# A change to a kernel

A Trainium2 kernel in raw Bass. Each change is traced through the code before it is run; then its result is given, and at the end why.

## The inputs

From the reference program:

~~~python
D_MODEL = 1024
BATCH = 1
SEQ = 256
DEPTH = 2
N_MEM = 256
EPS = 1e-6
Q_BLOCK = 128
FFN_DIM = 2816
A_HEADS = 4
A_Q_LORA = 384
A_KV_LORA = 256
A_NOPE = 128
A_ROPE = 64
A_V = 128
ROPE_BASE = 10000.0
B_HEADS = 4
B_HEAD_DIM = 128
B_WIDTH = B_HEADS * B_HEAD_DIM
B_CONV = 4
B_CHUNK = 128
C_HEADS = 8
C_Q_LORA = 384
C_KV_LORA = 256
C_NOPE = 128
C_V = 128
IDX_HEADS = 8
IDX_DIM = 64
TOPK_MAX = 256
X_HEADS = 4
X_HEAD_DIM = 128
AB_IN = A_Q_LORA + A_KV_LORA + A_ROPE + 3 * B_WIDTH
AB_SPLITS = (A_Q_LORA, A_Q_LORA + A_KV_LORA, A_Q_LORA + A_KV_LORA + A_ROPE,
             A_Q_LORA + A_KV_LORA + A_ROPE + B_WIDTH, A_Q_LORA + A_KV_LORA + A_ROPE + 2 * B_WIDTH)
AB_MIX = A_HEADS * A_V + B_WIDTH
C_IN = C_Q_LORA + C_KV_LORA + IDX_HEADS * IDX_DIM + IDX_DIM + IDX_HEADS
C_SPLITS = (C_Q_LORA, C_Q_LORA + C_KV_LORA, C_Q_LORA + C_KV_LORA + IDX_HEADS * IDX_DIM,
            C_Q_LORA + C_KV_LORA + IDX_HEADS * IDX_DIM + IDX_DIM)
N_EVEN = (DEPTH + 1) // 2
~~~

The reference program's inputs, by name, type and shape:

~~~text
x: float32 [1, 256, 1024]
mem: float32 [1, 256, 1024]
positions: int32 [1, 256]
norm_g: float32 [2, 8, 1024]
mem_norm_g: float32 [2, 1024]
ffn_w_gate: float32 [2, 2, 1024, 2816]
ffn_w_up: float32 [2, 2, 1024, 2816]
ffn_w_down: float32 [2, 2, 2816, 1024]
xa_wq: float32 [2, 1024, 512]
xa_wk: float32 [2, 1024, 512]
xa_wv: float32 [2, 1024, 512]
xa_wo: float32 [2, 512, 1024]
ab_w_in: float32 [1, 1024, 2240]
ab_w_out: float32 [1, 1024, 1024]
mla_cq_g: float32 [1, 384]
mla_ckv_g: float32 [1, 256]
mla_w_uq: float32 [1, 384, 768]
mla_w_ukv: float32 [1, 256, 1024]
ml_conv_w: float32 [1, 4, 512]
ml_conv_b: float32 [1, 512]
ml_wq: float32 [1, 4, 128, 128]
ml_wk: float32 [1, 4, 128, 128]
ml_w_gates: float32 [1, 1536, 8]
ml_b_gates: float32 [1, 8]
ml_gn_g: float32 [1, 512]
ml_skip: float32 [1, 512]
c_w_in: float32 [1, 1024, 1224]
c_w_out: float32 [1, 1024, 1024]
c_cq_g: float32 [1, 384]
c_ckv_g: float32 [1, 256]
c_w_uq: float32 [1, 384, 1024]
c_w_uk: float32 [1, 8, 256, 128]
c_w_uv: float32 [1, 8, 256, 128]
~~~

## The kernel

This version passes the check below. Parts that the changes do not touch are left out, as marked.

~~~python
import numpy as np
import concourse.bass as bass
from concourse import mybir
from contextlib import ExitStack
F32, F32R, I32 = mybir.dt.float32, mybir.dt.float32r, mybir.dt.int32
ALU, ACT, AX = mybir.AluOpType, mybir.ActivationFunctionType, mybir.AxisListType
P = 128
TOK, D, L = 256, 1024, 2
NT, KT = TOK // P, D // P
FF = 2816
PAIRS = FF // (2 * P)
EPS = 1e-6
HD = 128
ROPE, HALF = 64, 32
QL, KVL = 384, 256
# ... lines 16 to 24 left out
BANKS = 4
# ... lines 26 to 29 left out
def weight_chunks(A):
# ... lines 31 to 33 left out
    def add(name, *parts, split=True, down=False):
        out.append((name, parts, split, down))
    def fill(s):
        if s in FILL:
            n, l, i = FILL[s][1], int(FILL[s][2]), int(FILL[s][4])
            add(FILL[s], cols(A[f'xa_w{n}'][l], 256 * i, 256 * (i + 1)))
    def ffn(s):
# ... lines 41 to 43 left out
        def up(p):
            add(f"G{s}.{p}", cols(g, 2 * P * p, 2 * P * (p + 1)))
            add(f"U{s}.{p}", cols(u, 2 * P * p, 2 * P * (p + 1)))
        up(0)
        for p in range(PAIRS):
            if p + 1 < PAIRS:
                up(p + 1)
            add(f"D{s}.{p}", d[2 * P * p:2 * P * (p + 1)].rearrange("(k p) n -> p k n", p=P), down=True)
    def rows(name, w):
        for i in range(w.shape[0] // (2 * P)):
            add(f"{name}.{i}", w[2 * P * i:2 * P * (i + 1)].rearrange("(k p) n -> p k n", p=P), down=True)
    def cross(l, s):
        fill(s)
        for name in [f"xq{l}.0", f"xq{l}.1"] + XA_FILL[l]:
            i = int(name[4])
            add(name, cols(A[f'xa_w{name[1]}'][l], 256 * i, 256 * (i + 1)))
# ... lines 60 to 63 left out
    for name, c0, c1 in AB_COLS[:7]:
        add(name, cols(w, c0, c1))
    uq = [cols(A['mla_w_uq'][0], 384 * i, 384 * (i + 1)) for i in range(2)]
    add("ua", *uq, *(A[n][0].rearrange("h p n -> p h n") for n in ('ml_wq', 'ml_wk')), split=False)
    add("ub", cols(A['mla_w_ukv'][0], 0, 1024), split=False)
    for name, c0, c1 in AB_COLS[7:]:
        add(name, cols(w, c0, c1))
# ... lines 71 to 75 left out
    for name, *parts in C_COLS:
        add(name, *[cols(A['c_w_in'][0], c0, c1) for c0, c1 in parts])
# ... lines 78 to 80 left out
    add("ca", *uq, uk[0], split=False)
    add("cb", uk[1], *uv, split=False)
# ... lines 83 to 86 left out
AB_COLS = [("ab.0", 0, 256), ("ab.1", 256, 512), ("ab.2", 448, 704), ("xm.0", 704, 960), ("xm.1", 960, 1216),
# ... lines 88 to 90 left out
UNITS = [("mla", t, i) for t in range(NT) for i in range(2)]
# ... lines 92 to 103 left out
def bank_uses():
    out = []
    def fill(s):
        if s in FILL:
# ... lines 108 to 114 stand in the diff
        u = units_of(f"xa{l}")
        fill(s)
        xv = XA_FILL[l]
        out.extend([f"xq{l}.0", f"xq{l}.1", f"score{u[0]}", f"score{u[1]}", xv[0], f"score{u[2]}", f"pT{u[0]}"] +
# ... lines 119 to 123 left out
    names("ab.0 ab.1 ab.2 xm.0 xm.1 vm.0 vm.1 cqT.0 cqT.1 ckvT uqn.0 uqr.0 uqn.1 uqr.1 kT.0 kT.1 v.0 v.1 "
# ... lines 125 to 132 left out
    out.extend(SPARSE.format(*units_of("dsa")).split())
# ... lines 134 to 144 left out
FFNS = {0: 0, 3: 1, 4: 2, 7: 3}
RAW_INPUT = (0, 2, 3, 4, 5, 6, 7)
CROSSES = (2, 6)
LAST_USE = {"ua": "ktok", "ub": "v.1", "ca": "cuq.1.1", "cb": "cuv.1.1"}
# ... lines 149 to 151 left out
def build(nc, A, out):
    ctx = ExitStack()
    with ctx:
        def sb(name, shape, dt=F32):
            return ctx.enter_context(nc.sbuf_tensor(name, shape, dt))
        def sem(name):
            return ctx.enter_context(nc.semaphore(name))
        raw = sb("raw", [P, RAWS, CH])
        w_ring = sb("w_ring", [P, RING, 2, CH], F32R)
# ... lines 161 to 168 stand in the diff
        QT = sb("QT", [P, 8, TOK])
        KTs = sb("KTs", [P, 8, TOK])
        V = sb("V", [P, 2, NT, 512])
        XK = sb("XK", [P, 4, TOK])
        XV = sb("XV", [P, NT, 512])
        work = sb("work", [P, 3200])
# ... lines 175 to 207 left out
        U = len(UNITS)
        nmax = sb("nmax", [P, U, 2])
        esum = sb("esum", [P, U, 2])
        einv = sb("einv", [P, U, 2])
# ... lines 212 to 217 left out
        xn = QT[:, :, :].rearrange("p a b -> p (a b)").rearrange("p (t n) -> p t n", t=NT)
        stage = KTs[:, :, :].rearrange("p a b -> p (a b)").rearrange("p (t n) -> p t n", t=NT)
        Vf = V[:, :, :, :].rearrange("p a b c -> p (a b c)")
# ... lines 221 to 226 stand in the diff
        pT = work[:, 2048:3072].rearrange("p (a h k n) -> p a h k n", a=2, h=2, k=2)
        grow, prow = work[:, 2048:2048 + P], work[0:64, 2304:2304 + P]
        rin = work[:, 0:640].rearrange("p (t h n) -> p t h n", t=NT, h=5)
        rout = work[:, 640:1664].rearrange("p (t h n) -> p t h n", t=NT, h=8)
        rtmp = work[:, 1664:2304].rearrange("p (a t h n) -> p a t h n", a=2, t=NT, h=5)
# ... lines 232 to 235 left out
        rbc = latf[:, TOK:2 * TOK]
# ... lines 237 to 257 left out
        C = {c[0]: n for n, c in enumerate(chunks)}
        n_split, n_down, seen_s, seen_d = [], [], 0, 1
        for _, _, split, down in chunks:
            seen_s, seen_d = seen_s + split, seen_d + down
# ... lines 262 to 265 left out
        assert len(T) == len(tickets)
# ... lines 267 to 271 left out
        raw_full = [sem(f"raw_full{i}") for i in range(RAWS)]
        resident_full = {name: sem(f"resident_full_{name}") for name in LAST_USE}
        split_hi = sem("split_hi")
        split_lo = sem("split_lo")
# ... lines 276 to 281 stand in the diff
        square_done = [sem(f"square_done{t}") for t in range(NT)]
        rstd_done = [sem(f"rstd_done{t}") for t in range(NT)]
        xn_done = [sem(f"xn_done{t}") for t in range(NT)]
        y0_full, y1_half = sem("y0_full"), sem("y1_half")
# ... lines 286 to 311 left out
        og_done = sem("og_done")
        out_f, out_hi = sem("out_f"), sem("out_hi")
        ki_done, rel_done, rel_used = sem("ki_done"), sem("rel_done"), sem("rel_used")
        act_chain, dve_chain, pool_chain = sem("act_chain"), sem("dve_chain"), sem("pool_chain")
# ... lines 316 to 330 stand in the diff
        def full(name):
            n = T[name]
            return bank_full[n % BANKS], n // BANKS + 1
        def size(c):
# ... lines 335 to 337 left out
        for c, (_, parts, split, _) in enumerate(chunks):
            if split:
                count[(n_split[c] - 1) % RAWS] += 16 * len(parts)
            landings.append(count[(n_split[c] - 1) % RAWS] if split else 16 * len(parts))
        def raw_of(c):
            return (n_split[c] - 1) % RAWS
        def landed(c, i=0):
            name, _, split, _ = chunks[c]
            if not split:
                return resident_full[name], landings[c]
            return raw_full[raw_of(c)], landings[c] + 16 * (3 * TURN // RAWS) * i
        def used(c):
# ... lines 350 to 356 stand in the diff
            c = (s // 4 * 8 + 2 * (s % 4)) * KT + k
            return gcol[:, c:c + 1]
        CW, CB, GN, SK, CQ, CKV, CCQ, CCKV, MG = 0, 16, 20, 24, 28, 31, 33, 36, 38
        NP = MG + L * KT
        def mem_gain(name, k):
            c = MG + int(name[2]) * KT + k
# ... lines 363 to 367 left out
        def later(pair, step, i):
            return pair[0], pair[1] + step * i
        block = ctx.enter_context(nc.Block())
        @block.sync
        def _(sp):
# ... lines 373 to 375 left out
            def load_parameters():
# ... lines 377 to 384 left out
                assert r == NP
            def load(c, src=None, i=0):
                if n_split[c] > RAWS:
                    sp.wait_ge(split_lo, n_split[c] - RAWS + 3 * TURN * i)
                k, n = size(c)
                r = raw_of(c)
                dst = raw[:, r, 0:k * n].rearrange("p (k n) -> p k n", k=k)
                n0 = 0
                for part in (chunks[c][1] if src is None else [src]):
                    n1 = n0 + part.shape[2]
                    sp.dma_start(dst[:, :, n0:n1], part).then_inc(raw_full[r], 16)
# ... lines 396 to 404 left out
            def load_ffn(s):
                l, j = s // 4, (s % 4) // 2
                g, u, d = A['ffn_w_gate'][l, j], A['ffn_w_up'][l, j], A['ffn_w_down'][l, j]
                c0 = C[f"G{s}.0"]
                c1 = c0 + 2 + 3 * PEEL
# ... lines 410 to 414 left out
                with sp.Fori(0, TURNS) as i:
                    for q in range(TURN):
                        c, p = c1 + 3 * q, PEEL + q
                        up = [w[:, bass.ds(i * (TURN * 2 * P) + 2 * P * (p + 1), 2 * P)]
# ... lines 419 to 421 left out
                        load(c + 2, d[bass.ds(i * (TURN * 2 * P) + 2 * P * p, 2 * P), :]
                             .rearrange("(k p) n -> p k n", p=P), i)
                for c in range(c1 + 3 * TURN * TURNS, c0 + 3 * PAIRS):
                    load(c)
            c = 0
            while c < len(chunks):
                if chunks[c][0][0] == "G":
                    load_ffn(int(chunks[c][0][1:].split(".")[0]))
                    c += 3 * PAIRS
# ... lines 431 to 444 left out
        def _(pool):
# ... lines 446 to 450 left out
            def load_gain(s):
                row = A['norm_g'][s // 4, 2 * (s % 4) + 1:2 * (s % 4) + 2, :]
                pool.dma_start(gain_row[:, :], row.to_broadcast([P, D])).then_inc(gain_full, 16)
# ... lines 454 to 457 left out
            def rms(name, t):
# ... lines 459 to 461 left out
                f = 4.0 if post and sub in FFNS else float(HD) if name[:3] == "pre" and sub in CROSSES else 1.0
                eps = (eps_in[:, sub, t:t + 1] if post and sub in FFNS
                       else eps_in[:, 5, t:t + 1] if name in ("ccq", "cckv") else f * EPS)
                f /= NORM_WIDTH.get(name, D)
                if post:
                    pool.wait_ge(square_done[t], squares[name] - 1)
                    link(pool.tensor_scalar(part[:, n, t:t + 1], ss[:, n, t, 0:1], f, eps, ALU.mult, ALU.add))
                    eps = part[:, n, t:t + 1]
                pool.wait_ge(square_done[t], squares[name])
                link(pool.tensor_scalar(ms[:, n, t:t + 1], ss[:, n, t, post:post + 1], f, eps, ALU.mult, ALU.add))
                pool.tensor_tensor(rstd[:, n, t:t + 1], ms[:, n, t:t + 1], minus_half[:, 0:1], ALU.pow)\
                    .then_inc(rstd_done[t], 1)
                if name[:3] == "pre" and (sub in FFNS or sub == 5):
                    link(pool.tensor_scalar(eps_in[:, sub, t:t + 1], ms[:, n, t:t + 1],
                                            (4.0 if sub in FFNS else 1.0) * EPS, 0.0, ALU.mult, ALU.add))
# ... lines 477 to 480 left out
            with nc.allow_non_contiguous_dma(reason="256 positions, 96 gate rows"):
# ... lines 482 to 484 left out
            pool.dma_start(b_gates[:, :], A['ml_b_gates'].to_broadcast([P, 8])).then_inc(gates_load, 16)
# ... lines 486 to 523 left out
        def _(pe):
            order = iter(tickets)
            def take(name, i=0):
                n = T[name]
                if isinstance(i, int):
# ... lines 529 to 535 stand in the diff
            def ready(name):
                pe.wait_ge(*freed[name])
            def weights(c, i=0):
                k, n = size(c)
                pe.wait_ge(split_lo, n_split[c] + 3 * TURN * i)
                return [w[:, c % RING, 0:k * n].rearrange("p (k n) -> p k n", k=k) for w in (w_hi, w_lo)]
# ... lines 542 to 547 left out
            def input_ready(s, t, half):
                pe.wait_ge(input_done[t], 2 * s + half + 1)
            def feature_terms(o, hi, lo, a_hi, a_lo, j, gate=None):
                for k in range(KT):
                    if gate is not None and k % 4 == 0:
                        for t in range(NT):
                            input_ready(gate, t, k // 4)
                    wh, wl = hi[:, k, P * j:P * (j + 1)], lo[:, k, P * j:P * (j + 1)]
                    nc.tensor.matmul(o, wh, a_hi[:, k, :], start=(k == 0), stop=False)
                    nc.tensor.matmul(o, wh, a_lo[:, k, :], start=False, stop=False)
                    last = nc.tensor.matmul(o, wl, a_hi[:, k, :], start=False, stop=(k == KT - 1))
                return last
            def token_terms(o, hi, lo, a_hi, a_lo, t, gate=None):
                for k in range(KT):
                    if gate is not None and k % 4 == 0:
                        input_ready(gate, t, k // 4)
                    ah, al = a_hi[:, k, P * t:P * (t + 1)], a_lo[:, k, P * t:P * (t + 1)]
                    nc.tensor.matmul(o, ah, hi[:, k, :], start=(k == 0), stop=False)
                    nc.tensor.matmul(o, ah, lo[:, k, :], start=False, stop=False)
                    last = nc.tensor.matmul(o, al, hi[:, k, :], start=False, stop=(k == KT - 1))
                return last
            def feature_major(name, a_hi, a_lo, i=0, gate=None):
                hi, lo = weights(C[name], i)
                out_ = take(name, i)
                for j in range(2):
# ... lines 573 to 578 stand in the diff
                out_ = take(name)
                for t in range(NT):
                    last = token_terms(out_[:, 256 * t:256 * t + n], hi, lo, a_hi, a_lo, t)
                filled(name, last)
            def fill(s, half, out_=None):
# ... lines 584 to 586 left out
                if half == 0:
                    pe.wait_ge(mem_split, 4)
                    out_ = take(name)
                hi, lo = weights(C[name])
                terms = feature_terms if name[1] == "k" else token_terms
                last = terms(out_[:, TOK * half:TOK * (half + 1)], hi, lo, m_hi, m_lo, half)
                if half:
                    filled(name, last)
                return out_
            def begin(s, out_=None):
                if out_ is None:
                    out_ = fill(s, 0)
# ... lines 599 to 601 left out
                fill(s, 1, out_)
            def mixer_begin(s, names):
                out_ = fill(s, 0)
                if s not in RAW_INPUT:
                    input_transposes(s, 0)
                fill(s, 1, out_)
                outs = []
                for t in range(NT):
                    for n, name in enumerate(names):
                        if t == 0:
                            outs.append(take(name))
                        hi, lo = weights(C[name])
                        last = token_terms(outs[n][:, 256 * t:256 * (t + 1)], hi, lo, h_hi, h_lo, t,
                                           s if n == 0 else None)
                        if t:
                            filled(name, last)
                        elif n == 0:
                            input_transposes(s, 1)
            def down_half(c, t, half, a_hi, a_lo, first, final):
                hi, lo = weights(c)
                for k in range(2):
                    ah, al = a_hi[:, k, P * t:P * (t + 1)], a_lo[:, k, P * t:P * (t + 1)]
                    for a, w in ((ah, hi), (ah, lo), (al, hi)):
                        last = nc.tensor.matmul(
                            psum[:, 2 * t + half, :], a, w[:, k, 512 * half:512 * (half + 1)],
                            start=(first and k == 0 and a is ah and w is hi),
                            stop=(final and k == 1 and a is al))
                return last
            def down_tile(c, t, a_hi, a_lo, first, final, i=0):
                hi, lo = weights(c, i)
                for k in range(2):
                    ah, al = a_hi[:, k, P * t:P * (t + 1)], a_lo[:, k, P * t:P * (t + 1)]
                    for a, w in ((ah, hi), (ah, lo), (al, hi)):
                        for half in range(2):
                            last = nc.tensor.matmul(
                                psum[:, 2 * t + half, :], a, w[:, k, 512 * half:512 * (half + 1)],
                                start=(first and k == 0 and a is ah and w is hi),
                                stop=(final and k == 1 and a is al))
                return last
            def down(c, a_hi, a_lo, first, i=0):
                for t in range(NT):
                    last = down_tile(c, t, a_hi, a_lo, first, False, i)
                last.then_inc(down_done, 1)
# ... lines 645 to 651 left out
            def last_downs_1(pair, s, first=False):
                for half in range(2):
                    for n, (c, a_hi, a_lo) in enumerate(pair):
# ... lines 655 to 658 left out
                        if half:
                            last.then_inc(down_done, 1)
                        elif final:
                            last.then_inc(y1_half, 1)
            def transposes(name, tiles):
                out_ = take(name)
                for n, tile in enumerate(tiles):
                    last = nc.tensor.transpose(out_[:, P * n:P * (n + 1)], tile, ident[:, :])
                filled(name, last)
            def input_transposes(s, t):
# ... lines 669 to 675 left out
                for k in range(KT):
                    ins = nc.tensor.transpose(y[:, t, P * k:P * (k + 1)], src[:, t, P * k:P * (k + 1)], ident[:, :])
                    if (s, t, k) == (0, 0, 0):
                        ins.then_inc(down_done, 1)
                    if k % 4 == 3:
                        ins.then_inc(turned[t], 1)
            def ffn(s):
                base = FFNS[s] * PAIRS
# ... lines 684 to 693 stand in the diff
                        pe.wait_ge(par_done, 1)
                    down(C[f"D{s}.{p}"], g_hi[:, p % 2], g_lo[:, p % 2], p == 0, i)
                def row_factors():
                    for t in range(NT):
                        pe.wait_ge(rdiag_done, NT * FFNS[s] + t + 1)
# ... lines 699 to 705 left out
                def memory_transposes():
                    for t in range(NT):
                        pe.wait_ge(xn_done[t], 1)
                    for k in range(KT):
                        for t in range(NT):
                            a = TOK * (k % 2) + P * t
                            last = nc.tensor.transpose(psum[:, k // 2, a:a + P], stage[:, t, P * k:P * (k + 1)],
# ... lines 713 to 720 stand in the diff
                    triple(p)
                with pe.Fori(0, TURNS) as i:
                    for q in range(TURN):
# ... lines 724 to 733 stand in the diff
                last_downs_1(pair, s)
            def down_rows(name, i, first=False):
                down(C[f"{name}.{i}"], h_hi[:, 2 * i:2 * i + 2], h_lo[:, 2 * i:2 * i + 2], first)
            def last_rows(name, n):
                return [(C[f"{name}.{i}"], h_hi[:, 2 * i:2 * i + 2], h_lo[:, 2 * i:2 * i + 2]) for i in (n - 2, n - 1)]
            def scores(u):
                kind, t, pair = UNITS[u]
                name = f"score{u}"
                out_ = take(name)
                keys = XK if kind[:2] == "xa" else KTs
                n = P * key_tiles(u)
                for j in range(2):
                    h = 2 * pair + j
                    o = out_[:, TOK * j:TOK * j + n]
# ... lines 748 to 752 left out
                filled(name, last)
# ... lines 754 to 757 left out
            def values(u):
                kind, t, pair = UNITS[u]
                ready(f"pT{u}")
                out_ = take(f"pv{u}")
                n = key_tiles(u)
                for j in range(2):
                    h = 2 * pair + j
                    for k in range(n):
                        v = (XV[:, k, HD * h:HD * (h + 1)] if kind[:2] == "xa"
                             else V[:, h // 4, k, HD * (h % 4):HD * (h % 4 + 1)])
                        last = nc.tensor.matmul(out_[:, P * j:P * (j + 1)], v, pT[:, u % 2, j, k, :],
                                                start=(k == 0), stop=(k == n - 1))
                filled(f"pv{u}", last)
            def up(name, tiles, rows=P):
                out_ = take(name)
                for cols, terms in tiles:
                    for n, (a, b) in enumerate(terms):
                        last = nc.tensor.matmul(out_[0:rows, cols], a, b, start=(n == 0), stop=(n == len(terms) - 1))
                filled(name, last)
            def cross(l, s, out_=None):
                u0, u1, u2, u3 = units_of(f"xa{l}")
                begin(s, out_)
                feature_major(f"xq{l}.0", h_hi, h_lo, gate=s)
                feature_major(f"xq{l}.1", h_hi, h_lo)
# ... lines 782 to 810 left out
            out_ = take("gains")
            filled("gains", nc.tensor.transpose(out_[:, 0:P], grow[:, :], ident[:, :]))
            ffn(0)
            mixer_begin(1, ["ab.0", "ab.1"])
            token_major("ab.2", h_hi, h_lo)
            feature_major("xm.0", h_hi, h_lo)
            feature_major("xm.1", h_hi, h_lo)
            token_major("vm.0", h_hi, h_lo)
            token_major("vm.1", h_hi, h_lo)
# ... lines 820 to 826 left out
            for i in range(2):
                w = resident(f"uq.{i}")
                hw = HD + ROPE
                up(f"uqn.{i}", [(slice(TOK * j, TOK * (j + 1)),
# ... lines 831 to 833 left out
                up(f"uqr.{i}", [(slice(P * t, P * (t + 1)),
# ... lines 835 to 838 left out
            for i in range(2):
                up(f"kT.{i}", [(slice(TOK * j, TOK * (j + 1)),
# ... lines 841 to 843 left out
            for t in range(NT):
                up(f"v.{t}", [(slice(0, 512), [(tile(latT[:, 3 + k, :], t), v_w[:, k]) for k in range(2)])])
# ... lines 846 to 851 left out
            for i in range(2):
                up(f"mq.{i}", [(slice(TOK * j, TOK * (j + 1)), [(w[:, 2 * i + j, :], xcT[:, 2 * i + j, :])])
# ... lines 854 to 873 left out
            out_ = take("gates")
# ... lines 875 to 934 left out
            token_major("c.2", h_hi, h_lo)
            feature_major("qi.0", h_hi, h_lo)
            feature_major("qi.1", h_hi, h_lo)
# ... lines 938 to 947 left out
            def relevance(t, i):
                n = P * (t + 1)
                up(f"rel{t}.{i}", [(slice(TOK * j, TOK * j + n),
                                    [(qiT[:, i, P * t:P * (t + 1)], kiT[:, j, 0:n])]) for j in range(2)])
            def queries(p):
                w = resident(f"cuq.{p // 2}")
                up(f"cuq.{p // 2}.{p % 2}", [(slice(TOK * j, TOK * (j + 1)),
                                              [(w[:, k, HD * (2 * (p % 2) + j):HD * (2 * (p % 2) + j + 1)], latT[:, k, :])
                                               for k in range(3)]) for j in range(2)])
            def keys(p):
                w = resident(f"cuk_{p // 2}").rearrange("p (h k) n -> p h k n", h=4)
                up(f"cuk.{p}", [(slice(TOK * j, TOK * (j + 1)),
                                 [(w[:, 2 * (p % 2) + j, k, :], latT[:, 3 + k, :]) for k in range(2)])
                                for j in range(2)])
            def latent_values(i, t):
                w = resident(f"cuv_{i}").rearrange("p (h k) n -> p h k n", h=4)
                up(f"cuv.{i}.{t}", [(slice(0, 512), [(tile(latT[:, 3 + k, :], t), w[:, :, k, :]) for k in range(2)])])
# ... lines 965 to 974 left out
            def output_rows(i, t):
                ready(f"pv{us[4 * t + i]}")
                last = down_tile(C[f"co.{i}"], t, h_hi[:, 2 * i:2 * i + 2], h_lo[:, 2 * i:2 * i + 2], i == 0, i == 3)
                if t == 1:
                    last.then_inc(down_done, 1)
# ... lines 980 to 1039 left out
            assert next(order, None) is None
        @block.scalar
        def _(act):
# ... lines 1043 to 1048 left out
            def hi_half(c, i=0):
                k, n = size(c)
                act.wait_ge(*landed(c, i))
                name = chunks[c][0]
                if not isinstance(i, int) and name[0] == "G":
# ... lines 1054 to 1060 stand in the diff
                        ins = nc.scalar.activation(w_hi[:, c % RING, o], raw[:, raw_of(c), o], ACT.Copy,
                                                   scale=mem_gain(name, j))
                    ins.then_inc(split_hi, 1)
                    return
# ... lines 1065 to 1071 left out
            def evacuate(name, dst, src=None, func=ACT.Copy, scale=1.0):
                act.wait_ge(*full(name))
                nc.scalar.activation(dst, bank(name) if src is None else src, func, scale=scale)\
# ... lines 1075 to 1082 left out
            def input_hi(s, t, halves=(0, 1)):
                for k in [4 * half + j for half in halves for j in range(4)]:
                    if k % 4 == 0:
                        act.wait_ge(turned[t], 2 * s + k // 4 + 1)
                    ins = nc.scalar.activation(h_hi[:, k, P * t:P * (t + 1)], y[:, t, P * k:P * (k + 1)], ACT.Copy,
# ... lines 1088 to 1090 left out
            def square_half(s, last, t, half):
# ... lines 1092 to 1095 left out
                else:
                    act.wait_ge(down_done, n_down[last])
# ... lines 1098 to 1139 left out
            def ffn(s):
                c0, base = C[f"G{s}.0"], FFNS[s] * PAIRS
                def silu(p, i=0):
                    act.wait_ge(scaled_done, base + p + 1 + TURN * i)
                    nc.scalar.activation(sg[:, p % 2, :], gs[:, p % 2, :], ACT.Silu).then_inc(silu_done, 1)
                def act_hi(p, i=0):
                    act.wait_ge(gu_done, base + p + 1 + TURN * i)
                    nc.scalar.activation(g_hi[:, p % 2].rearrange("p a n -> p (a n)"), gu[:, p % 2, :], ACT.Copy)\
# ... lines 1148 to 1163 left out
                act.wait_ge(rbc_full, FFNS[s] + 1)
                nc.scalar.activation(rbc, psum[:, 0, 0:TOK], ACT.Copy).then_inc(rbc_done, 1)
# ... lines 1166 to 1169 left out
                for p in range(PEEL):
                    triple(p)
                with act.Fori(0, TURNS) as i:
                    for q in range(TURN):
                        triple(PEEL + q, i)
                p = PAIRS - 1
                triple(p - 1)
                nxt[0] = c0 + 3 * PAIRS - 1
                silu(p)
                split_to(c0 + 3 * PAIRS)
# ... lines 1180 to 1203 left out
            def output_hi(u):
                kind, t, pair = UNITS[u]
                act.wait_ge(*full(f"pv{u}"))
# ... lines 1207 to 1262 left out
            for i, (name, c0, c1) in enumerate(AB_COLS[:3]):
                split_to(C[name] + 2)
                lo, hi = 256 * i, min(c1, QL + KVL)
                src = bank(name).rearrange("p (t n) -> p t n", t=NT)
                act.wait_ge(*full(name))
# ... lines 1268 to 1271 left out
            act.wait_ge(*freed["ab.1"])
            for t in range(NT):
                square("cq", t, lat[:, t, 0:QL])
            act.wait_ge(*freed["ab.2"])
# ... lines 1276 to 1285 left out
            for name, k in (("cqT.0", 0), ("cqT.1", 2), ("ckvT", 3)):
                n = 1 if name == "cqT.1" else 2
                act.wait_ge(*full(name))
# ... lines 1289 to 1295 left out
            for i in range(2):
                evacuate(f"uqn.{i}", QT[:, 2 * i:2 * i + 2, :].rearrange("p h n -> p (h n)"))
                act.wait_ge(*full(f"uqr.{i}"))
# ... lines 1299 to 1350 left out
            for i in range(2):
                act.wait_ge(*full(f"qc.{i}"))
# ... lines 1353 to 1382 left out
            for name, k in (("ccqT.0", 0), ("ccqT.1", 2), ("cckvT", 3)):
                n = 1 if name == "ccqT.1" else 2
                act.wait_ge(*full(name))
# ... lines 1386 to 1456 left out
        def mlstm_and_mla(dve, link, split_to, row_max, normalise, output_lo):
# ... lines 1458 to 1469 left out
            dve.wait_ge(*full("gates"))
# ... lines 1471 to 1483 left out
            dve.wait_ge(*full("cum"))
# ... lines 1485 to 1495 left out
            for t in range(NT):
                name = f"arow.{t}"
                dve.wait_ge(*full(name))
# ... lines 1499 to 1501 left out
                nc.vector.tensor_tensor(Dm[:, t], row, tri, ALU.add).then_inc(freed[name][0], 1)
# ... lines 1503 to 1525 left out
            for t in range(NT):
                name = f"S.{t}"
                dve.wait_ge(decay_done, t + 1)
                dve.wait_ge(*full(name))
# ... lines 1530 to 1536 left out
            for t in range(NT):
                for i in range(2):
                    name = f"num{t}.{i}"
                    dve.wait_ge(*full(name))
                    src = bank(name).rearrange("p (h n) -> p h n", h=2)[:, :, 0:HD + 1]
                    dst = nd[:, t, 2 * i:2 * i + 2, :]
                    if t == 0:
                        nc.vector.tensor_copy(dst, src).then_inc(freed[name][0], 1)
# ... lines 1545 to 1564 left out
            link(nc.vector.tensor_reduce(sm[:, 22, :], sq, AX.X, ALU.add))
            nc.vector.tensor_scalar(sm[:, 14, :], sm[:, 22, :], 1.0 / HD, EPS, ALU.mult, ALU.add).then_inc(var_done, 1)
# ... lines 1567 to 1570 left out
            for i in range(2):
                name = f"hnT.{i}"
                dve.wait_ge(*full(name))
                for j in range(2):
                    h = 2 * i + j
                    ins = nc.vector.scalar_tensor_tensor(otmp[:, h, :], bank(name)[:, TOK * j:TOK * (j + 1)],
                                                         pcol[:, GN + h:GN + h + 1], xcT[:, h, :], ALU.mult, ALU.add)
# ... lines 1578 to 1582 left out
            for i in range(2):
                output_counts[0] += 1
                dve.wait_ge(o_hi_done, output_counts[0])
                for k in (4 + 2 * i, 5 + 2 * i):
                    nc.vector.tensor_tensor(h_lo[:, k, :], otmp[:, k - 4, :], h_hi[:, k, :].bitcast(F32),
# ... lines 1588 to 1591 left out
        def _(dve):
# ... lines 1593 to 1598 left out
            def lo_half(c, i=0):
                k, n = size(c)
                dve.wait_ge(split_hi, n_split[c] + 3 * TURN * i)
                name = chunks[c][0]
                if name[:2] in ("xk", "xv"):
                    for j in range(KT):
                        o = slice(n * j, n * (j + 1))
# ... lines 1606 to 1617 left out
            def scale_rows(name, t, src, dst):
                n = norm_no[name]
                dve.wait_ge(rstd_done[t], n + 1)
                return nc.vector.tensor_scalar(dst, src, rstd[:, n, t:t + 1], None, ALU.mult)
            def input_lo(s, t, halves=(0, 1)):
                for k in [4 * half + j for half in halves for j in range(4)]:
                    if k % 4 == 0:
                        dve.wait_ge(h_hi_done, 4 * s + 2 * t + k // 4 + 1)
                    o = (slice(None), k, slice(P * t, P * (t + 1)))
                    ins = nc.vector.scalar_tensor_tensor(h_lo[o], y[:, t, P * k:P * (k + 1)], gain(s, k),
                                                         h_hi[o].bitcast(F32), ALU.mult, ALU.subtract)
# ... lines 1629 to 1632 left out
            def gained(s, t, halves=(0, 1)):
                for half in halves:
                    o = slice(512 * half, 512 * (half + 1))
# ... lines 1636 to 1639 left out
            def residual(s, t):
# ... lines 1641 to 1643 left out
                nc.vector.scalar_tensor_tensor(x[:, t, :], stage[:, t, :], rstd[:, n, t:t + 1],
                                               x[:, t, :], ALU.mult, ALU.add).then_inc(x_done[t], 1)
# ... lines 1646 to 1680 left out
            def row_scale(s):
                n = norm_no[f"pre{s}"]
                for t in range(NT):
                    dve.wait_ge(rstd_done[t], n + 1)
                    nc.vector.tensor_scalar(rdiag[:, P * t:P * (t + 1)], ident[:, :], rstd[:, n, t:t + 1], None,
# ... lines 1686 to 1701 stand in the diff
                    nc.vector.tensor_tensor(g_lo[:, p % 2].rearrange("p a n -> p (a n)"), gu[:, p % 2, :],
                                            g_hi[:, p % 2].rearrange("p a n -> p (a n)").bitcast(F32),
                                            ALU.subtract).then_inc(g_lo_done, 1)
                def triple(p, i=0):
# ... lines 1706 to 1711 left out
                        lo_half(c + 1, i)
                    act_lo(p, i)
                    if p:
# ... lines 1715 to 1720 stand in the diff
                split_to(c0 + 4)
                dve.wait_ge(rbc_done, FFNS[s] + 1)
                for p in range(PEEL):
                    triple(p)
                with dve.Fori(0, TURNS) as i:
                    for q in range(TURN):
                        triple(PEEL + q, i)
                p = PAIRS - 1
                triple(p - 1)
                nxt[0] = c0 + 3 * PAIRS - 1
# ... lines 1731 to 1735 left out
            def mem_lo():
                for b in range(4):
                    dve.wait_ge(mem_hi_done, b + 1)
                    o = (slice(None), slice(2 * b, 2 * b + 2), slice(None))
# ... lines 1740 to 1742 left out
            def row_max(u):
                kind, t, pair = UNITS[u]
                name = f"score{u}"
                dve.wait_ge(*full(name))
                b = bank(name).rearrange("p (h n) -> p h n", h=2)
                if kind[:2] == "xa":
                    link(nc.vector.tensor_reduce(einv[:, u, :], b, AX.X, ALU.max))
# ... lines 1750 to 1754 left out
                m = (cmask if kind == "mla" else dmask)[:, t, 0:w].unsqueeze(1).to_broadcast([P, 2, w])
                scale = (HD + ROPE) ** -0.5 if kind == "mla" else HD ** -0.5
                nc.vector.scalar_tensor_tensor(s_sb[:, u % 2, :, 0:w], b[:, :, 0:w], scale, m, ALU.mult, ALU.add)\
                    .then_inc(freed[name][0], 1)
                dve.wait_ge(*freed[name])
                nc.vector.tensor_reduce(nmax[:, u, :], s_sb[:, u % 2, :, 0:w], AX.X, ALU.max, negate=True)\
                    .then_inc(max_done, 1)
            def normalise(u):
# ... lines 1763 to 1770 left out
                nc.vector.tensor_tensor(p_sb[:, u % 2, :, 0:w], p_sb[:, u % 2, :, 0:w],
                                        einv[:, u, :].unsqueeze(2).to_broadcast([P, 2, w]), ALU.mult)\
                    .then_inc(prob_done, 1)
            def output_lo(u):
# ... lines 1775 to 1777 left out
                o = (slice(None), slice(2 * pair, 2 * pair + 2), slice(P * t, P * (t + 1)))
                nc.vector.tensor_tensor(h_lo[o], bank(f"pv{u}")[:, 0:2 * P].rearrange("p (h n) -> p h n", h=2),
                                        h_hi[o].bitcast(F32), ALU.subtract).then_inc(freed[f"pv{u}"][0], 1)
# ... lines 1781 to 1819 left out
            for part in TWO_PI:
                link(nc.vector.scalar_tensor_tensor(a0, a1, -part, a0, ALU.mult, ALU.add))
            link(nc.vector.tensor_scalar(a0, a0, 0.5, None, ALU.mult))
            link(nc.vector.scalar_tensor_tensor(a1, a0, -1.0, a0, ALU.mult, ALU.min))
            nc.vector.tensor_scalar(a1, a1, float(np.pi / 2), None, ALU.add).then_inc(sin_args, 1)
# ... lines 1825 to 1830 left out
            link(nc.vector.tensor_scalar(cos[:, :, :], cos[:, :, :], 1.0, None, ALU.add))
# ... lines 1832 to 1838 left out
            for i in range(2):
                dve.wait_ge(*freed[f"xm.{i}"])
                for h in (2 * i, 2 * i + 1):
                    link(nc.vector.tensor_scalar(ogT[:, h, :], xmT[:, h, 0:TOK], pcol[:, CW + h:CW + h + 1],
                                                 pcol[:, CB + h:CB + h + 1], ALU.mult, ALU.add))
# ... lines 1844 to 1870 left out
            dve.wait_ge(*full("c.2"))
# ... lines 1872 to 1962 left out
~~~

## The check

Each version is built for the chip and then run in the instruction-level simulator with its race detector on. The run must end, and the outputs must be finite and agree with the reference within bounds. A version can fail by a data race, a semaphore race, a deadlock, NaN or inf, wrong values, a read of memory that it has not written, or a refusal by the build. The simulator fills memory that was never written with NaN and refuses most reads of bytes that still belong to an earlier tile.

## Change 1, to the kernel above

~~~diff
--- before.py
+++ after.py
@@ -108,7 +108,7 @@
             out.append(FILL[s])
     def ffn(s):
         fill(s)
-        out.extend(f"{w}{s}.{p}" for p in range(PAIRS) for w in "GU")
+        out.extend(f"{w}{s}.{p}{j}" for p in range(PAIRS) for w in "GU" for j in "ab")
     def names(text):
         out.extend(text.split())
     def cross(l, s):
@@ -161,8 +161,8 @@
         w_hi, w_lo = w_ring[:, :, 0, :], w_ring[:, :, 1, :]
         w_raw = nc.alloc_sbuf_tensor_at("w_raw", [P, RING, 2 * CH], F32, offset=nc.sbuf_base - 4 * RING * 2 * CH)
         x = sb("x_state", [P, NT, D])
-        h_hi = sb("h_hi", [P, KT, TOK], F32R)
-        h_lo = sb("h_lo", [P, KT, TOK], F32R)
+        h_both = sb("h_both", [P, KT, 2, TOK], F32R)
+        h_hi, h_lo = h_both[:, :, 0, :], h_both[:, :, 1, :]
         m_hi = sb("m_hi", [P, KT, TOK], F32R)
         m_lo = sb("m_lo", [P, KT, TOK], F32R)
         gain_row = sb("gain_row", [P, D])
@@ -221,6 +221,7 @@
         junk = Vf.rearrange("p (t n) -> p t n", t=NT)
         sg = Vf[:, 0:1024].rearrange("p (a n) -> p a n", a=2)
         gs = work[:, 0:1024].rearrange("p (a n) -> p a n", a=2)
+        up_sum = work[:, 1024:2048].rearrange("p (a n) -> p a n", a=2)
         gu = Vf[:, 1024:2048].rearrange("p (a n) -> p a n", a=2)
         s_sb = work[:, 0:1024].rearrange("p (a h n) -> p a h n", a=2, h=2)
         p_sb = work[:, 1024:2048].rearrange("p (a h n) -> p a h n", a=2, h=2)
@@ -276,6 +277,7 @@
         down_done = sem("down_done")
         bank_full = [sem(f"bank_full{i}") for i in range(BANKS)]
         bank_read = [sem(f"bank_read{i}") for i in range(BANKS)]
+        sum_done = sem("sum_done")
         scaled_done, silu_done, gu_done = sem("scaled_done"), sem("silu_done"), sem("gu_done")
         rdiag_done, rbc_full, rbc_done = sem("rdiag_done"), sem("rbc_full"), sem("rbc_done")
         g_hi_done, g_lo_done = sem("g_hi_done"), sem("g_lo_done")
@@ -316,15 +318,15 @@
         out_done = sem("out_done")
         PEEL, TURN = 1, 4
         TURNS = (PAIRS - PEEL - 2) // TURN
-        assert PEEL + TURN * TURNS + 2 == PAIRS and 2 * TURN % BANKS == 0
+        assert PEEL + TURN * TURNS + 2 == PAIRS and 4 * TURN % BANKS == 0
         assert 3 * TURN % RING == 0 and 3 * TURN % RAWS == 0
+        SUMS = ("Ga", "Gb", "Ua", "Ub")
         freed, count = {}, [0] * BANKS
         for n, name in enumerate(tickets):
             b = n % BANKS
             if name[0] in "GU":
-                s, p = map(int, name[1:].split("."))
-                v = FFNS[s] * PAIRS + p + 1
-                freed[name] = (scaled_done if name[0] == "G" else gu_done, v)
+                s, p = map(int, name[1:-1].split("."))
+                freed[name] = (sum_done, 4 * (FFNS[s] * PAIRS + p) + SUMS.index(name[0] + name[-1]) + 1)
             else:
                 count[b] += 1
                 freed[name] = (bank_read[b], count[b])
@@ -350,7 +352,7 @@
             name, _, _, down = chunks[c]
             if down:
                 return down_done, n_down[c]
-            return full(LAST_USE.get(name, name))
+            return full(name + "b" if name[0] in "GU" else LAST_USE.get(name, name))
         def bank(name):
             return psum[:, 4 + T[name] % BANKS, :]
         def gain(s, k):
@@ -529,7 +531,7 @@
                     assert next(order) == name, name
                 if n >= BANKS:
                     s, v = freed[tickets[n - BANKS]]
-                    pe.wait_ge(s, v + TURN * i)
+                    pe.wait_ge(s, v + 4 * TURN * i)
                 return psum[:, 4 + n % BANKS, :]
             def filled(name, ins):
                 ins.then_inc(bank_full[T[name] % BANKS], 1)
@@ -573,6 +575,22 @@
                     last = feature_terms(out_[:, TOK * j:TOK * (j + 1)], hi, lo, a_hi, a_lo, j,
                                          gate if j == 0 else None)
                 filled(name, last)
+            def gate_or_up(name, i=0, gate=None):
+                hi, lo = weights(C[name], i)
+                for j in range(2):
+                    out_ = take(f"{name}{'ab'[j]}", i)
+                    o = slice(P * j, P * (j + 1))
+                    for k in range(KT):
+                        if gate is not None and j == 0 and k % 4 == 0:
+                            for t in range(NT):
+                                input_ready(gate, t, k // 4)
+                        if k:
+                            nc.tensor.matmul(out_[:, 0:TOK], lo[:, k, o], h_hi[:, k, :], start=False, stop=False)
+                        last = nc.tensor.matmul(out_[:, :], hi[:, k, o], h_both[:, k].rearrange("p a n -> p (a n)"),
+                                                start=(k == 0), stop=(k == KT - 1))
+                        if k == 0:
+                            nc.tensor.matmul(out_[:, 0:TOK], lo[:, k, o], h_hi[:, k, :], start=False, stop=False)
+                    filled(f"{name}{'ab'[j]}", last)
             def token_major(name, a_hi, a_lo):
                 hi, lo = weights(C[name])
                 n = size(C[name])[1]
@@ -684,10 +702,10 @@
                 def act_ready(p, i=0):
                     pe.wait_ge(g_lo_done, base + p + 1 + TURN * i)
                 def triple(p, i=0):
-                    feature_major(f"G{s}.{p + 1}", h_hi, h_lo, i=i)
+                    gate_or_up(f"G{s}.{p + 1}", i)
                     if p == 0:
                         row_factors()
-                    feature_major(f"U{s}.{p + 1}", h_hi, h_lo, i=i)
+                    gate_or_up(f"U{s}.{p + 1}", i)
                     act_ready(p, i)
                     if (s, p) == (0, 0):
                         pe.wait_ge(mem_split, 4)
@@ -713,8 +731,8 @@
                                                        ident[:, :])
                     last.then_inc(mem_full, 1)
                 begin(s)
-                feature_major(f"G{s}.0", h_hi, h_lo, gate=s)
-                feature_major(f"U{s}.0", h_hi, h_lo)
+                gate_or_up(f"G{s}.0", gate=s)
+                gate_or_up(f"U{s}.0")
                 if s == 0:
                     memory_transposes()
                 for p in range(PEEL):
@@ -724,10 +742,11 @@
                         triple(PEEL + q, i)
                 for p in range(PEEL + 1, PEEL + TURN * TURNS + 1):
                     for w in "GU":
-                        assert next(order) == f"{w}{s}.{p}"
+                        for j in "ab":
+                            assert next(order) == f"{w}{s}.{p}{j}"
                 p = PAIRS - 1
-                feature_major(f"G{s}.{p}", h_hi, h_lo)
-                feature_major(f"U{s}.{p}", h_hi, h_lo)
+                gate_or_up(f"G{s}.{p}")
+                gate_or_up(f"U{s}.{p}")
                 pair = [(C[f"D{s}.{q}"], g_hi[:, q % 2], g_lo[:, q % 2]) for q in (p - 1, p)]
                 act_ready(p - 1)
                 last_downs_0(pair, ready=lambda: act_ready(p))
@@ -1054,7 +1073,7 @@
                     act.wait_ge(down_done, n_down[c + 2] - 2 + TURN * i)
                 elif c >= RING:
                     s, v = used(c - RING)
-                    act.wait_ge(s, v + (0 if s is down_done else 2 * TURN // BANKS) * i)
+                    act.wait_ge(s, v + (0 if s is down_done else 4 * TURN // BANKS) * i)
                 if name[:2] in ("xk", "xv"):
                     for j in range(KT):
                         o = slice(n * j, n * (j + 1))
@@ -1686,16 +1705,24 @@
                                             ALU.mult).then_inc(rdiag_done, 1)
             def ffn(s):
                 c0, base = C[f"G{s}.0"], FFNS[s] * PAIRS
+                def sums(w, p, dst, i=0):
+                    for j in range(2):
+                        name = f"{w}{s}.{p}{'ab'[j]}"
+                        dve.wait_ge(*later(full(name), 4 * TURN // BANKS, i))
+                        nc.vector.tensor_reduce(dst[:, p % 2, TOK * j:TOK * (j + 1)],
+                                                bank(name).rearrange("p (a n) -> p n a", a=2), AX.X, ALU.add)\
+                            .then_inc(sum_done, 1)
+                    dve.wait_ge(sum_done, freed[name][1] + 4 * TURN * i)
                 def gate_scale(p, i=0):
-                    dve.wait_ge(*later(full(f"G{s}.{p}"), 2 * TURN // BANKS, i))
-                    nc.vector.tensor_tensor(gs[:, p % 2, :].rearrange("p (a n) -> p a n", a=2),
-                                            bank(f"G{s}.{p}").rearrange("p (a n) -> p a n", a=2),
-                                            rbc.unsqueeze(1).to_broadcast([P, 2, TOK]), ALU.mult)\
+                    if p:
+                        sums("G", p, gs, i)
+                    g = gs[:, p % 2, :].rearrange("p (a n) -> p a n", a=2)
+                    nc.vector.tensor_tensor(g, g, rbc.unsqueeze(1).to_broadcast([P, 2, TOK]), ALU.mult)\
                         .then_inc(scaled_done, 1)
                 def gate_up(p, i=0):
+                    sums("U", p, up_sum, i)
                     dve.wait_ge(silu_done, base + p + 1 + TURN * i)
-                    dve.wait_ge(*later(full(f"U{s}.{p}"), 2 * TURN // BANKS, i))
-                    nc.vector.tensor_tensor(gu[:, p % 2, :], sg[:, p % 2, :], bank(f"U{s}.{p}"), ALU.mult)\
+                    nc.vector.tensor_tensor(gu[:, p % 2, :], sg[:, p % 2, :], up_sum[:, p % 2, :], ALU.mult)\
                         .then_inc(gu_done, 1)
                 def act_lo(p, i=0):
                     dve.wait_ge(g_hi_done, base + p + 1 + TURN * i)
@@ -1715,6 +1742,7 @@
                         lo_half(c + 2, i)
                 split_to(c0 + 2)
                 row_scale(s)
+                sums("G", 0, gs)
                 split_to(c0 + 3)
                 if s == 0:
                     mem_lo()
~~~

### Trace

1. The hunks in order.
- Tickets: each G and U chunk becomes two, `a` and `b`, so 22 tickets per FFN become 44.
- `h_both [P,KT,2,TOK]` replaces two tensors; `h_hi` and `h_lo` become strided views.
- `up_sum` is `work[:,1024:2048]`; semaphore `sum_done` is added.
- `freed` for G/U moves to `sum_done` and the assert to `4 * TURN`; `used` takes name + "b"; `take` steps by 4*TURN.
- `gate_or_up` is new, and the PE `triple`, first, last and skipped-ticket code follows it.
- Scalar: the ring wait steps by 4*TURN//BANKS.
- Vector: `sums` is added, `gate_scale` works in place, `gate_up` reads `up_sum`, and `sums("G", 0, gs)` runs before `split_to(c0 + 3)`.

2. Ticket arithmetic. PAIRS = 2816/256 = 11, PEEL 1, TURN 4, TURNS = (11-1-2)//4 = 2, and 1+8+2 = 11. PE takes G0a, G0b, U0a, U0b, then triple(0) takes pair 1. The loop takes pairs 2 to 9, and `range(PEEL + 1, PEEL + TURN * TURNS + 1)` = 2..9 consumes them in the order p, w, j. The tail takes pair 10. The list comprehension has the same nesting, so `next(order)` matches. Parsing "G0.10a": `name[1:-1]` gives "0.10" and the last character "a", as wanted.

3. Loop offsets. One turn uses 4*4 = 16 tickets, 4 per bank, so `full` rises by 4 per turn: `4 * TURN // BANKS` = 4, as `later` and `hi_half` use. `sum_done` rises by 16 per turn, as `take` uses. In the loop, ticket n-4 of G(p+1)a is G(p)a, so every wait there is on `sum_done`. Counts agree for trips 0 and 1 and for the tail, where i = 0 and names are absolute.

4. Does the order of `sum_done` increments match the table? The table says G(p)a +1, G(p)b +2, U(p)a +3, U(p)b +4 over 4(base+p). Vector runs `sums("G", 0, gs)` first (values 1, 2), then `gate_up(0)` makes 3, 4, then `gate_scale(1)` makes 5, 6. This needs `gate_scale(p)` before `gate_up(p)` and both before pair p+1. The calls inside `triple` are left out, but silu waits `scaled_done` of p and `gate_up(p)` waits silu of p, so that half is forced. A `gate_scale(p+1)` hoisted ahead of `gate_up(p)` cannot be ruled out from print; the uniform `triple(p)` with `act_lo(p)` suggests none. At the end of FFN 0 the count is 44, and G of the next FFN starts at 4*11+1 = 45.

5. PSUM accumulation. At k = 0 `start=(k == 0)` writes all 512 columns of the bank, which clears and sets the bits for the whole bank. The `lo` product then adds to columns 0:256. For k = 1..7 the `lo` product goes first and the 512-wide one second, so the k = 7 wide matmul is last and carries stop and the `filled` increment. The PSUM page of the Trainium skill says matmuls without the first flag add where the bit is set, so columns 0:256 hold hi·h_hi + lo·h_hi and 256:512 hold hi·h_lo. Their sum is the old three terms. Output is 512 fp32, exactly one bank.

6. Operands. `h_both[:, k].rearrange("p a n -> p (a n)")` is 2×256 adjacent elements: contiguous, 512 moving columns. Printed uses of `h_hi` only slice and bitcast (`h_hi[o].bitcast(F32)`), which a view allows; a merge of k and n in left-out lines would be refused, and none is printed. Size is unchanged: 8*2*256*4 = 16384 bytes against 8192+8192. The gate waits `input_ready` for both t at k = 0 and 4 before reading both halves, so h_lo is written too.

7. `tensor_reduce` reads one PSUM input, [P,256,2] with step 256 in the last dim, and writes [P,256] fp32 to SBUF. X is the free axis, which the vector engine can reduce. Legal.

8. Is the early `sums("G", 0, gs)` needed, and does it block? G1a takes G0a's bank, and `row_factors` follows G1, so G0 must be freed before `rbc_done`. Vector waits full(G0.0b), which needs weights c0 (split by then), inputs, and banks of tickets 4 and 3 before U0's pair. Then PE does G1 and row_factors, scalar copies rbc, Vector enters triple(0), sums U0 before waiting silu, and U1 gets its banks. For s = 0 `mem_lo` comes after; G0 precedes `memory_transposes` on PE, so no loop closes.

9. A bank now needed earlier: U{s}.0b takes the bank of the ticket just before G0a, which is FILL[s] where it exists. Before, U1 took it, after `row_factors`. If the fill were evacuated only after the rbc copy, PE would stop at U0b with rbc never filled. The evacuation's place is left out, so this stays open as a possible hang.

10. Steady state. The special G case `n_down[c + 2] - 2` fits RING = 4, since G(p+1) at index 3p+2 minus 4 is D(p-2). Scalar's U(p+1) split then waits G(p)b, and D(p) waits U(p)b. For p = 5: Vector sums G5, scales, splits G6; PE runs G6 into banks freed by G5's sums; Vector sums U5 and waits silu. U6 gets its banks while D5 needs only U5b. Nothing waits backward. With `used` naming "b", slot reuse follows the last reader of both column halves.

11. Buffers. `gs[p%2]` is rewritten at p after `gate_up(p-2)` waited `silu_done`, so Silu has read it. Each in-place scale follows `dve.wait_ge(sum_done, ...)`, which closes the same-engine read after write that the Vector page warns about. `up_sum[p%2]` was read by `gate_up(p-2)`; `act_lo(p-2)` waited `g_hi_done`, itself after `gu_done`, so the read is over.

12. Overlap of `up_sum` with `p_sb` and part of `rout`/`rtmp`. Its first write waits full(U.0a), and PE's probability transposes precede that in program order; matmuls complete in order. Later writers of `work` follow PE work behind `g_lo_done`. `gs` for pair 0 is now written before rbc, while `rdiag` is still to be read by PE; where `rdiag` lives is left out, so an alias with `work[:,0:512]` cannot be excluded, though none is printed.

13. The shift from 22 to 44 tickets moves later names to other banks. All users go through `T[name] % BANKS`, `freed` and `full`, so nothing printed fixes a bank. Vector reads banks 4..7 only after `full`, and PE returns only after the `freed` wait (`sum_done` for G/U), so no collision.

14. Weighing: no printed fault. The open points are the fill evacuation (hang), `rdiag`'s place (race) and left-out merges of `h_hi` (refusal). The riskiest new access is the early write of `gs` and reuse of G0's banks, closed by `dve.wait_ge(sum_done, freed[name][1] + 4 * TURN * i)` and the `take` wait. The forecast is a pass, with a hang as the likeliest alternative.

Verdict before the run: it passes the check (chance of passing: 78 in 100).

### Result

The version passed the check. It also gave the right result on a Trainium2 chip.

## Why change 1 passed

A near version deadlocked:

~~~text
DeadlockException: Deadlock detected!
simulate(): machine quiescent with 43 timeline(s) still parked — deadlock:
  core 0 I-1079: parked on SemWait { wait: SyncWait { sync_type: semaphore, id: 117, ant_name: Some("sum_done"), wait_mode: sem_ge_imm, wait_value: Some(1), wait_reg: None }, receive_overhead_ns: 29 }
  core 0 I-1097: parked on DeviceA
~~~

From that version to this one:

~~~diff
--- before.py
+++ after.py
@@ -1715,5 +1715,6 @@
                     dve.wait_ge(sum_done, freed[name][1] + 4 * TURN * i)
                 def gate_scale(p, i=0):
-                    sums("G", p, gs, i)
+                    if p:
+                        sums("G", p, gs, i)
                     g = gs[:, p % 2, :].rearrange("p (a n) -> p a n", a=2)
                     nc.vector.tensor_tensor(g, g, rbc.unsqueeze(1).to_broadcast([P, 2, TOK]), ALU.mult)\
@@ -1742,4 +1743,5 @@
                 split_to(c0 + 2)
                 row_scale(s)
+                sums("G", 0, gs)
                 split_to(c0 + 3)
                 if s == 0:
~~~

The place where it could break is FFN 0's start. Four tickets, G0.0a, G0.0b, U0.0a and U0.0b, now fill all four banks. G0.1a therefore reuses G0.0a's bank, and `take` waits for its `freed` entry: `sum_done` at 4*0+0+1 = 1. In PE's `triple(0)`, `row_factors()` comes only after `gate_or_up(f"G{s}.{p + 1}", i)`. Vector waits `dve.wait_ge(rbc_done, FFNS[s] + 1)` before `triple(0)`.

The near version reduced G0.0 only inside `gate_scale(0)`, behind that wait. PE waited for Vector's sum, Vector for Scalar's rbc copy, and Scalar for PE's row factors: a cycle. The message agrees: `sum_done`, wait value 1. It does not name the engine or the other waits, but in the printed code only PE's `take` of G0.1a waits for `sum_done` at 1; Vector's own waits on it start at 2.

The line that keeps this version right is `sums("G", 0, gs)`, before the `rbc_done` wait; `if p:` stops a second sum. In the earlier kernel each of G and U took one bank per pair, so pair 0 filled only two of the four banks, and G0.1 took neither of them and needed no `scaled_done` from pair 0. The deciding rule comes from the code: a bank's next writer waits for its reader, which must not itself need that writer's later work.

The trace in hindsight. Step 8 decided it: "G0 must be freed before rbc_done" is the cycle the near version ran into. One clause there is false: Vector does not need the "banks of tickets 4 and 3 before U0's pair". In the later FFNs G{s}.0a and G{s}.0b take the banks of the tickets 4 and 3 before G{s}.0a, which are 6 and 5 before U{s}.0a.

Step 10's "RING = 4" is a guess: no printed line gives it, though the printed chunk order and `n_down[c + 2] - 2` fit it. Step 4's call order, step 9's fill evacuation and step 12's place of `rdiag` rested on left-out lines. The simulator and chip runs show no failure from them; the chip run alone cannot exclude a latent race.

To carry over. When a change makes a tile take more PSUM banks of a fixed ring, find the first writer that reuses each bank. Check that the read freeing it stands ahead of any wait that depends on work that writer's engine issues later.
